# A change to a kernel

A Trainium2 kernel in Tile for eight cores. Each change is traced through the code before it is run; then its result is given, and at the end why.

## The inputs

From the reference program:

~~~python
D_MODEL = 1024
BATCH = 1
SEQ = 1024
DEPTH = 2
N_META = 16
D_MIX = 1024
FOURIER_HEADS = 4
FOURIER_HEAD_DIM = 64
D_FOURIER = FOURIER_HEADS * FOURIER_HEAD_DIM
POOL_WINDOWS = (2, 4, 8, 16)
N_POOL_GROUPS = 4
POOL_GROUP_DIM = 64
D_POOL = N_POOL_GROUPS * POOL_GROUP_DIM
MLA_HEADS = 4
QK_NOPE_DIM = 128
QK_ROPE_DIM = 64
V_HEAD_DIM = 128
D_ATTN = MLA_HEADS * V_HEAD_DIM
Q_LORA_RANK = 384
KV_LORA_RANK = 256
ROPE_THETA = 10000.0
QUERY_BLOCK = 128
NORM_EPS = 1e-6
IN_SIZES = (D_FOURIER, D_FOURIER, D_POOL, D_POOL, Q_LORA_RANK, KV_LORA_RANK, QK_ROPE_DIM, D_ATTN)
D_IN = 2 * D_FOURIER + 2 * D_POOL + Q_LORA_RANK + KV_LORA_RANK + QK_ROPE_DIM + D_ATTN
kernel_name = "hymba_fnet_pool_mla_encoder"
_drawn_inputs = setup_float32
def setup_float32(seed: int = 0) -> dict:
    key = jax.random.key(0)
    ks = jax.random.split(key, 13)
    f32 = jnp.float32
    nrm = lambda k, shape, fan: jax.random.normal(k, shape, f32) * (fan ** -0.5)
    return {
        "x": jax.random.normal(ks[0], (BATCH, SEQ, D_MODEL), f32),
        "meta_tokens": jax.random.normal(ks[1], (N_META, D_MODEL), f32),
        "norm_w": 1.0 + 0.02 * jax.random.normal(ks[2], (DEPTH, D_MODEL), f32),
        "w_in": nrm(ks[3], (DEPTH, D_MODEL, D_IN), D_MODEL),
        "fourier_w": nrm(ks[4], (DEPTH, FOURIER_HEADS, FOURIER_HEAD_DIM, FOURIER_HEAD_DIM), FOURIER_HEAD_DIM),
        "pool_w": nrm(ks[5], (DEPTH, N_POOL_GROUPS, POOL_GROUP_DIM, POOL_GROUP_DIM), POOL_GROUP_DIM),
        "pool_scale": 1.0 + 0.02 * jax.random.normal(ks[6], (DEPTH, D_POOL), f32),
        "q_norm_w": 1.0 + 0.02 * jax.random.normal(ks[7], (DEPTH, Q_LORA_RANK), f32),
        "w_uq": nrm(ks[8], (DEPTH, Q_LORA_RANK, MLA_HEADS * (QK_NOPE_DIM + QK_ROPE_DIM)), Q_LORA_RANK),
        "kv_norm_w": 1.0 + 0.02 * jax.random.normal(ks[9], (DEPTH, KV_LORA_RANK), f32),
        "w_ukv": nrm(ks[10], (DEPTH, KV_LORA_RANK, MLA_HEADS * (QK_NOPE_DIM + V_HEAD_DIM)), KV_LORA_RANK),
        "w_out": nrm(ks[11], (DEPTH, D_MIX, D_MODEL), D_MIX),
        "final_norm_w": 1.0 + 0.02 * jax.random.normal(ks[12], (D_MODEL,), f32),
    }
def setup_float32(seed=0):
    import zlib
    import numpy as np
    out = dict(_drawn_inputs(seed))
    spreads = {}
    factors = {'norm_w': 4.224,
     'pool_scale': 7.785,
     'q_norm_w': 8.0,
     'kv_norm_w': 8.0,
     'final_norm_w': 2.888}
    for name, (base, spread) in spreads.items():
        noise = np.random.default_rng([zlib.crc32(name.encode()), seed]).standard_normal(out[name].shape)
        drawn = base * np.exp(spread * noise) if base else spread * noise
        out[name] = __import__('jax').numpy.asarray(drawn.astype(out[name].dtype))
    for name, factor in factors.items():
        out[name] = (out[name] * factor).astype(out[name].dtype)
    return out
def setup_inputs():
    return {k: jnp.asarray(v).astype(jnp.bfloat16) for k, v in setup_float32(0).items()}
~~~

## The kernel

This version passes the check below. Parts that the changes do not touch are left out, as marked.

~~~python
import numpy as np
import concourse.bass as bass
from concourse import mybir
F16 = mybir.dt.float16
F32 = mybir.dt.float32
BF = mybir.dt.bfloat16
AF = mybir.ActivationFunctionType
ALU = mybir.AluOpType
AX = mybir.AxisListType.X
G8 = [list(range(8))]
P = 128
NM = 16
N1 = 144
L = 1040
KD = 8
EPS = 1e-6
SCALE = 192.0 ** -0.5
OUT_S = 8.0
H_S = 1.0 / 16.0
MR = P - NM
GRP = [(0, 1, 2), (3, 4, 5), (6, 7)]
def input_shard_spec():
    return {"x": (None, ("core_a", "core_b", "hbm"), None)}
# ... lines 24 to 26 left out
    cs = np.zeros((8, P, N1), np.float64)
# ... lines 28 to 73 left out
def kernel(tc, ins, outs):
    nc = tc.nc
    tab_np, cs_np, band_np, misc_np = _tables()
    tab_d = nc.inline_tensor(tab_np, name="dft_tab")
    cs_d = nc.inline_tensor(cs_np, name="rope_tab")
    band_d = nc.inline_tensor(band_np, name="band_tab")
    misc_d = nc.inline_tensor(misc_np, name="misc_tab")
    from contextlib import ExitStack
    with ExitStack() as es:
        es.enter_context(tc.manual_schedule(engines={mybir.EngineType.PE, mybir.EngineType.SP, mybir.EngineType.DVE, mybir.EngineType.Activation}))
        Body(es, tc, ins, outs, tab_d, cs_d, band_d, misc_d).run()
class Body:
    def __init__(self, es, tc, ins, outs, tab_d, cs_d, band_d, misc_d):
        self.tc, self.nc, self.ins, self.outs = tc, tc.nc, ins, outs
        self.tab_d, self.cs_d, self.band_d, self.misc_d = tab_d, cs_d, band_d, misc_d
        self.cp = es.enter_context(tc.sbuf_pool(name="const", bufs=1))
        self.wp = es.enter_context(tc.sbuf_pool(name="work", bufs=1))
        self.ap = es.enter_context(tc.sbuf_pool(name="attn", bufs=2))
        self.pA = es.enter_context(tc.psum_pool(name="pA", bufs=2))
        self.pB = es.enter_context(tc.psum_pool(name="pB", bufs=4))
    def psA(self, shape, dt=F32, name="A"):
        return self.pA.tile(shape, dt, name=name, tag="A")
    def psB(self, shape, dt=F32, name="B"):
        return self.pB.tile(shape, dt, name=name, tag="B")
    def gated(self, gate, dma):
        if gate is not None:
            self.tc.add_manual_dep(
                dma.ins, gate.ins.name,
                mybir.DependencyInfo(mybir.DependencyClass.Sync, mybir.DependencyReason.DATA),
                reason="keep the gather ahead of this load on the DMA queues")
        return dma
    CH = [(1408, 1728), (1024, 1408), (0, 256), (512, 768), (1728, 2240), (256, 512), (768, 1024)]
    def load_chunk(self, l, i, gate=None):
        nc = self.nc
        a, b = self.CH[i]
        wi = self.ins["w_in"][l].rearrange("(k p) c -> p k c", p=P)
        t = self.cp.tile([P, KD, b - a], BF, name=f"w_in{l}_{a}", tag=f"w_in_{a}")
        self.w_in[l][(a, b)] = t
        self.gated(gate, nc.sync.dma_start(out=t[:], in_=wi[:, :, a:b]))
    def w(self, l, a, n=P):
        for (lo, hi), t in self.w_in[l].items():
            if lo <= a and a + n <= hi:
                return t[:, :, a - lo:a - lo + n]
    def load_early(self, l):
        nc, cp, ins = self.nc, self.cp, self.ins
        self.load_chunk(l, 0)
        t = cp.tile([P, 2, 4, 256], BF, name=f"w_ukv{l}")
        self.w_ukv.append(t)
        nc.sync.dma_start(out=t[:], in_=ins["w_ukv"][l].rearrange("(k p) (h c) -> p k h c", p=P, h=4))
        self.load_chunk(l, 1)
        t = cp.tile([P, 3, 4, 192], BF, name=f"w_uq{l}")
        self.w_uq.append(t)
        nc.sync.dma_start(out=t[:], in_=ins["w_uq"][l].rearrange("(k p) (h c) -> p k h c", p=P, h=4))
        self.load_chunk(l, 2)
        self.load_chunk(l, 3)
    def load_late(self, l, gate):
        nc, cp, ins = self.nc, self.cp, self.ins
        pid = self.pid
        if l == 0:
            self.gated(gate, nc.sync.dma_start(out=self.tab[:], in_=self.tab_d[bass.ds(pid * P, P), :].rearrange("p (r c) -> p r c", r=9)))
        for i in (4, 5, 6):
            self.load_chunk(l, i, gate)
        for b in range(2):
            for nm, t in (("fourier_w", self.fw_raw[l]), ("pool_w", self.pw_bd[l])):
                src = ins[nm][l].rearrange("(j b) c d -> b c j d", b=2)
                self.gated(gate, nc.sync.dma_start(out=t[64 * b:64 * b + 64, :, 64 * b:64 * b + 64], in_=src[b]))
        if l == 0:
            self.gated(gate, nc.sync.dma_start(out=self.band[:], in_=self.band_d[bass.ds(pid * P, P), :].rearrange("p (g r c) -> p g r c", g=4, r=3)))
        t = cp.tile([P, KD, 1024], BF, name=f"w_out{l}")
        self.w_out.append(t)
        wo = ins["w_out"][l].rearrange("(k p) c -> p k c", p=P)
        self.gated(gate, nc.sync.dma_start(out=t[:, 0:4], in_=wo[:, 0:4]))
        self.gated(gate, nc.sync.dma_start(out=t[:, 4:8], in_=wo[:, 4:8]))
    def run(self):
        tc, nc, cp, wp, ap, ins = self.tc, self.nc, self.cp, self.wp, self.ap, self.ins
        self.w_in = [{}, {}]
        self.w_ukv, self.w_uq, self.w_out = [], [], []
        self.fw_raw = [cp.tile([P, 2, P], BF, name=f"fw{l}") for l in range(2)]
        self.pw_bd = [cp.tile([P, 2, P], BF, name=f"pw{l}") for l in range(2)]
        x_sb = cp.tile([P, 1024], BF, name="x_sb")
        m_sb = cp.tile([P, 1024], BF, name="m_sb")
        vec = cp.tile([32, P], BF, name="vec")
        self.misc = misc = cp.tile([P, 5, P], F16, name="misc")
        self.cs = cs = cp.tile([P, N1], F32, name="cs")
        self.tab = cp.tile([P, 9, 2 * N1], F16, name="tab")
        self.band = cp.tile([P, 4, 3, N1], F16, name="band")
        ones_bf = self.ones_bf = cp.tile([P, P], BF, name="ones_bf")
        nc.vector.memset(ones_bf[:], 1.0)
        nc.vector.memset(m_sb[:], 0.0)
        eps1 = self.eps1 = cp.tile([P, 1], F32, name="eps1")
        nc.gpsimd.memset(eps1[:], EPS * H_S * H_S)
        eps2 = cp.tile([P, 1], F32, name="eps2")
# ... lines 166 to 181 left out
        def warm(n):
            wt = self.psA([P, P], name="warm")
            for i in range(n):
                nc.tensor.matmul(wt[:], ones_bf[:], ones_bf[:], start=True, stop=True)
        warm(24)
        ident = self.ident = misc[:, 0, :]
        self.dup64 = misc[:, 3, :]
        identb = self.identb = cp.tile([P, P], BF, name="identb")
        nc.vector.tensor_copy(identb[:], ident)
        self.ident_h = ident_h = cp.tile([P, P], F16, name="ident_h")
        nc.gpsimd.tensor_scalar(ident_h[:], ident, 1.0 / (H_S * OUT_S), None, op0=ALU.mult)
        self.zeros = cp.tile([P, P], F16, name="zeros")
        nc.gpsimd.memset(self.zeros[:], 0.0)
        self.Pr = [cp.tile([P, 9 * P], F16, name=f"Pr{i}") for i in range(3)]
        for t in self.Pr:
            nc.gpsimd.memset(t[:, 1024:1024 + MR], 0.0)
        self.qmz = cp.tile([P, 4, P], F16, name="qmz")
        nc.gpsimd.memset(self.qmz[:], 0.0)
        self.qrm = cp.tile([P, P], F16, name="qrm")
# ... lines 201 to 203 left out
        vcol = cp.tile([P, 32], F32, name="vcol")
        nc.vector.tensor_copy(vcol[:, :30], pv[:, :30])
        self.qnw = [vcol[:, 16:19], vcol[:, 19:22]]
        self.kvnw = [vcol[:, 22:24], vcol[:, 24:26]]
        self.psc = cp.tile([P, 4], F32, name="psc")
        nc.vector.tensor_scalar(self.psc[:], vcol[:, 26:30], 1.0 / OUT_S, None, op0=ALU.mult)
        nws = cp.tile([P, 8], F32, name="nws")
# ... lines 211 to 213 left out
        for g, ds in enumerate(GRP):
# ... lines 215 to 219 left out
        self.hT, self.xnT, self.sqx = [], [], []
        self.new_stream(0)
        for g, ds in enumerate(GRP):
# ... lines 223 to 227 left out
        for g, ds in enumerate(GRP):
# ... lines 229 to 236 left out
        fs = cp.tile([P, 4], F32, name="fs")
        o_sb = cp.tile([P, 1024], BF, name="o_sb")
# ... lines 239 to 249 left out
    def new_stream(self, l):
        cp = self.cp
        self.hT.append(cp.tile([P, KD, N1], F16, name=f"hT{l}"))
        self.xnT.append(cp.tile([P, KD, N1], F16, name=f"xnT{l}", tag="xnT"))
        self.sqx.append(cp.tile([P, KD, N1], BF, name=f"sqx{l}", tag="sqx"))
    def norm_group(self, l, ps, ds):
        nc = self.nc
        h, x, sq = self.hT[l], self.xnT[l], self.sqx[l]
        sl = slice(ds[0], ds[-1] + 1)
        nc.vector.scalar_tensor_tensor(h[:, sl, :], ps, OUT_S * H_S, self.hT[0][:, sl, :], op0=ALU.mult, op1=ALU.add)
        for d in ds:
            if d % 3 == 2:
                nc.scalar.activation(x[:, d, :], h[:, d, :], AF.Copy, scale=self.nw[l][:, d:d + 1])
            else:
                nc.vector.tensor_scalar(x[:, d, :], h[:, d, :], self.nw[l][:, d:d + 1], None, op0=ALU.mult)
        nc.scalar.activation(sq[:, sl, :], h[:, sl, :], AF.Square)
    def prep_kr(self, l, eng):
        t = self.wp.tile([P, KD, P], BF, name=f"wkr2{l}")
        eng.tensor_copy(t[:, :, 0:64], self.w(l, 1664, 64))
        eng.tensor_copy(t[:, :, 64:96], self.w(l, 1696, 32))
        eng.tensor_copy(t[:, :, 96:128], self.w(l, 1664, 32))
        return t
    def prep_qr(self, l, eng):
        t = self.wp.tile([P, 3, 4, P], BF, name=f"wqr2{l}")
        w = self.w_uq[l]
        eng.tensor_copy(t[:, :, :, 0:64], w[:, :, :, 128:192])
        eng.tensor_copy(t[:, :, :, 64:96], w[:, :, :, 160:192])
        eng.tensor_copy(t[:, :, :, 96:128], w[:, :, :, 128:160])
        return t
    def layer(self, l):
        tc, nc, cp, wp, ap = self.tc, self.nc, self.cp, self.wp, self.ap
        NQ = N1 if l == 0 else P
        X = self.xnT[l]
        w_ukv, w_uq = self.w_ukv[l], self.w_uq[l]
        misc, cs, ident, ones_bf = self.misc, self.cs, self.ident, self.ones_bf
        psA, psB = self.psA, self.psB
        def proj(ps, lhs, n):
            for k in range(KD):
                nc.tensor.matmul(ps, lhs[:, k, :], X[:, k, :n], start=(k == 0), stop=(k == KD - 1))
        def rs(dst, src, tname):
            nc.scalar.activation(dst, src, AF.Ln)
            nc.scalar.activation(dst, dst, AF.Exp, scale=-0.5)
        sK = cp.tile([P, 5, P], F16, name=f"sK{l}")
        sV = cp.tile([P, 512], F16, name=f"sV{l}")
        sF = cp.tile([P, 288], F16, name=f"sF{l}")
        gK = cp.tile([P, 8, 640], F16, name=f"gK{l}", tag="gK")
        gV = cp.tile([P, 8, 512], F16, name=f"gV{l}", tag="gV")
        gF = cp.tile([P, 8, 288], F16, name=f"gF{l}", tag="gF")
        kM = wp.tile([P, 5, NM], F16, name="kM")
        mV = wp.tile([P, 512], F16, name="mV")
        wkr2 = self.prep_kr(l, nc.vector) if l == 0 else self.wkr2
        p0 = psB([P, 3, N1], name="p_kv")
        pq3 = psB([P, 3, N1], name="p_q")
        lk = [self.w(l, 1408), self.w(l, 1536), wkr2]
        lq = [self.w(l, 1024 + j * P) for j in range(3)]
        if l == 0:
            for j in range(2):
                proj(p0[:, j, :], lk[j], N1)
        else:
            for t in (p0, pq3):
                nc.tensor.matmul(t[:], self.zeros[:], self.hT[0][:, 0:3, :], start=True, stop=False)
            for k in range(KD):
                for j in range(3):
                    nc.tensor.matmul(p0[:, j, :], lk[j][:, k, :], X[:, k, :], start=False, stop=(k == KD - 1 and j == 2))
                for j in range(3):
                    nc.tensor.matmul(pq3[:, j, :NQ], lq[j][:, k, :], X[:, k, :NQ], start=False, stop=(k == KD - 1 and j == 2))
        sq = wp.tile([P, 2, N1], BF, name="sq")
        nc.scalar.activation(sq[:], p0[:, 0:2, :], AF.Square)
        pms = psB([P, 2, N1], name="pms")
        if l:
            for k in range(2):
                nc.tensor.matmul(pms[:, 1, :], ones_bf[:], sq[:, k, :], start=(k == 0), stop=(k == 1))
        for k in range(KD):
            nc.tensor.matmul(pms[:, 0, :], ones_bf[:], self.sqx[l][:, k, :], start=(k == 0), stop=(k == KD - 1))
        if l == 0:
            proj(p0[:, 2, :], wkr2[:], N1)
            for k in range(2):
                nc.tensor.matmul(pms[:, 1, :], ones_bf[:], sq[:, k, :], start=(k == 0), stop=(k == 1))
        R1 = wp.tile([P, N1], F32, name="R1")
        we = wp.tile([P, N1], F32, name="we")
        Tk = wp.tile([P, N1], F32, name="Tk")
        nc.vector.tensor_scalar(we[:], pms[:, 0, :], EPS / 1024.0, EPS * EPS * H_S * H_S, op0=ALU.mult, op1=ALU.add)
        nc.vector.scalar_tensor_tensor(Tk[:], pms[:, 1, :], 1.0 / 256.0, we[:], op0=ALU.mult, op1=ALU.add)
        nc.scalar.activation(R1[:], pms[:, 0, :], AF.Ln, scale=1.0 / 1024.0, bias=self.eps1[:])
        nc.scalar.activation(Tk[:], Tk[:], AF.Ln)
        nc.scalar.activation(R1[:], R1[:], AF.Exp, scale=-0.5)
        nc.scalar.activation(Tk[:], Tk[:], AF.Exp, scale=-0.5)
        csR = wp.tile([P, N1], F32, name="csR")
        nc.vector.tensor_tensor(csR[:], cs[:], R1[:], op=ALU.mult)
        ckn = wp.tile([P, 2, N1], F16, name="ckn")
        for ct in range(2):
            nc.vector.scalar_tensor_tensor(ckn[:, ct, :], p0[:, ct, :], self.kvnw[l][:, ct:ct + 1], Tk[:], op0=ALU.mult, op1=ALU.mult)
        krp = wp.tile([P, N1], F16, name="krp")
        nc.vector.tensor_tensor(krp[:], p0[:, 2, :], csR[:], op=ALU.mult)
        if l == 0:
            for j in range(3):
                proj(pq3[:, j, :NQ], lq[j], NQ)
        sqq = wp.tile([P, 3, N1], BF, name="sqq")
        nc.scalar.activation(sqq[:, :, :NQ], pq3[:, :, :NQ], AF.Square)
        psq = psB([P, N1], name="psq")
        for k in range(3):
            nc.tensor.matmul(psq[:, :NQ], ones_bf[:], sqq[:, k, :NQ], start=(k == 0), stop=(k == 2))
        pk = [psB([P, 3, N1], name="pk0"), psB([P, 2, N1], name="pk1")]
        for h in range(4):
            o = pk[h // 3][:, h % 3, :]
            for ct in range(2):
                nc.tensor.matmul(o, w_ukv[:, ct, h, 0:128], ckn[:, ct, :], start=(ct == 0), stop=(ct == 1))
        nc.tensor.matmul(pk[1][:, 1, :], self.dup64, krp[:], start=True, stop=True)
        nc.vector.tensor_copy(sK[:, 0:3, :], pk[0][:, :, 0:P])
        nc.scalar.copy(sK[:, 3:5, :], pk[1][:, :, 0:P])
        nc.scalar.copy(kM[:, 0:3, :], pk[0][:, :, P:N1])
        nc.vector.tensor_copy(kM[:, 3:5, :], pk[1][:, :, P:N1])
        pvv = psA([P, 2, 512], name="pvv")
        for m in range(2):
            for ct in range(2):
                nc.tensor.matmul(pvv[:, m, :], ckn[:, ct, m * NM:m * NM + P], w_ukv[:, ct, :, 128:256], start=(ct == 0), stop=(ct == 1))
        nc.scalar.copy(sV[:], pvv[:, 0, :])
        nc.vector.tensor_copy(mV[:], pvv[:, 1, :])
        with tc.collective(replica_groups=G8, shared_outs=[gK[:], gV[:], gF[:]], sems=3) as cc:
            incs = [cc.remote_dma_broadcast_einops(gK[:], sK[:].rearrange("p a b -> p (a b)"), remote_sem=cc.sems[0], repeat="R p f -> S p R f")]
            incs.append(cc.remote_dma_broadcast_einops(gV[:], sV[:], remote_sem=cc.sems[1], repeat="R p f -> S p R f"))
            Tq = wp.tile([P, N1], F32, name="Tq")
            nc.vector.scalar_tensor_tensor(Tq[:, :NQ], psq[:, :NQ], 1.0 / 384.0, we[:, :NQ], op0=ALU.mult, op1=ALU.add)
            rs(Tq[:, :NQ], Tq[:, :NQ], "tq")
            cqn = wp.tile([P, 3, N1], F16, name="cqn")
            for k in range(3):
                nc.vector.scalar_tensor_tensor(cqn[:, k, :NQ], pq3[:, k, :NQ], self.qnw[l][:, k:k + 1], Tq[:, :NQ], op0=ALU.mult, op1=ALU.mult)
            wqr2 = self.prep_qr(l, nc.vector) if l == 0 else self.wqr2
            uT = wp.tile([P, 4, N1], F16, name="uT")
            pf_ = psB([P, 2, N1], name="p_f")
            proj(pf_[:, 0, :], self.w(l, 0), N1)
            proj(pf_[:, 1, :], self.w(l, 128), N1)
            R1b = R1[:, None, :].to_broadcast([P, 2, N1])
            nc.vector.tensor_tensor(uT[:, 0:2, :], pf_[:], R1b, op=ALU.mult)
            qn = wp.tile([P, 4, N1], F16, name="qn")
            qr = wp.tile([P, 4, N1], F16, name="qr")
            for hp in range(2):
                pq = psB([P, 2, N1], name="pq")
                pr = psB([P, 2, N1], name="pr")
                for hh in range(2):
                    h = hp * 2 + hh
                    for k in range(3):
                        nc.tensor.matmul(pq[:, hh, :NQ], w_uq[:, k, h, 0:128], cqn[:, k, :NQ], start=(k == 0), stop=(k == 2))
                for hh in range(2):
                    h = hp * 2 + hh
                    for k in range(3):
                        nc.tensor.matmul(pr[:, hh, :NQ], wqr2[:, k, h, :], cqn[:, k, :NQ], start=(k == 0), stop=(k == 2))
                nc.scalar.copy(qn[:, hp * 2:hp * 2 + 2, :NQ], pq[:, :, :NQ])
                nc.vector.tensor_tensor(qr[:, hp * 2:hp * 2 + 2, :NQ], pr[:, :, :NQ], cs[:, None, :NQ].to_broadcast([P, 2, NQ]), op=ALU.mult)
            if l == 0:
                qmz, qrm = self.qmz, self.qrm
                for h in range(4):
                    nc.gpsimd.tensor_copy(qmz[:, h, 32 * h:32 * h + NM], qn[:, h, P:N1])
                nc.gpsimd.tensor_copy(qrm[:].rearrange("p (h n) -> p h n", h=4)[:, :, 0:NM], qr[:, :, P:N1])
            pp_ = psB([P, 2, N1], name="p_p")
            proj(pp_[:, 0, :], self.w(l, 512), N1)
            proj(pp_[:, 1, :], self.w(l, 640), N1)
            nc.vector.tensor_tensor(uT[:, 2:4, :], pp_[:], R1b, op=ALU.mult)
            ptk = psB([P, 2, 2, P], F16, name="ptk")
            for m in range(2):
                for j in range(2):
                    nc.tensor.transpose(ptk[:, m, j, :], uT[:, j, m * NM:m * NM + P], ident)
            fM = wp.tile([P, 256], F16, name="fM")
            gate = nc.scalar.copy(sF[:, 0:256], ptk[:, 0].rearrange("p a b -> p (a b)"))
            nc.vector.tensor_copy(fM[:], ptk[:, 1].rearrange("p a b -> p (a b)"))
            ed = sF[:, 256:288].rearrange("p (a e) -> p a e", a=2)
            nc.gpsimd.tensor_copy(ed[:, :, 0:8], uT[:, 2:4, 0:8])
            nc.gpsimd.tensor_copy(ed[:, :, 8:16], uT[:, 2:4, 120:128])
            incs.append(cc.remote_dma_broadcast_einops(gF[:], sF[:], remote_sem=cc.sems[2], repeat="R p f -> S p R f"))
            cc.wait_inc(cc.sems[0], incs[0], acquire=[gK[:]])
            cc.wait_inc(cc.sems[1], incs[1], acquire=[gV[:]])
            cc.wait_inc(cc.sems[2], incs[2], acquire=[gF[:]])
        ptok = wp.tile([P, 3, 256], F16, name="ptok")
        pp2 = psB([P, 2, 2, P], F16, name="pp2")
        for m in range(2):
            for j in range(2):
                nc.tensor.transpose(pp2[:, m, j, :], uT[:, 2 + j, m * NM:m * NM + P], ident)
        nc.vector.tensor_copy(ptok[:, 0:2, :], pp2[:].rearrange("p m a b -> p m (a b)"))
        if l == 0:
# ... lines 429 to 431 left out
        gT = cp.tile([P, 8, N1], F16, name=f"gT{l}", tag="gT")
        mix = cp.tile([P, 8, N1], F16, name=f"mix{l}", tag="mix")
        gcols = [1728, 1856, 1984, 2112, 256, 384, 768, 896]
        late = []
        def flush():
            while late:
                late.pop(0)()
        def gates(grp):
            flush()
            pg = psB([P, 3, N1], name="pg")
            n = len(grp)
            for j, gi in enumerate(grp):
                proj(pg[:, j, :NQ], self.w(l, gcols[gi]), NQ)
            sl = slice(grp[0], grp[-1] + 1)
            graw = ap.tile([P, 3, N1], F16, name="graw")
            gcl = ap.tile([P, 3, N1], F16, name="gcl")
            ge = ap.tile([P, 3, N1], F32, name="ge")
            nc.vector.tensor_tensor(graw[:, :n, :NQ], pg[:, :n, :NQ], R1[:, None, :NQ].to_broadcast([P, n, NQ]), op=ALU.mult)
            nc.vector.tensor_scalar(gcl[:, :n, :NQ], graw[:, :n, :NQ], -43.0, None, op0=ALU.max)
            nc.scalar.activation(ge[:, :n, :NQ], gcl[:, :n, :NQ], AF.Exp, scale=-1.0)
            nc.scalar.activation(ge[:, :n, :NQ], ge[:, :n, :NQ], AF.Ln, bias=1.0)
            nc.scalar.activation(gcl[:, :n, :NQ], ge[:, :n, :NQ], AF.Exp, scale=-1.0)
            late.append(lambda: nc.vector.tensor_tensor(gT[:, sl, :NQ], gcl[:, :n, :NQ], graw[:, :n, :NQ], op=ALU.mult))
        Zs = wp.tile([P, 2, 2, N1], F16, name="Zs")
        def fourier(ct):
            pz = psB([P, 2, N1], name="pz")
            for r in range(9):
                lhs = gF[:, r, ct * P:(ct + 1) * P] if r < 8 else fM[:, ct * P:(ct + 1) * P]
                rhs = self.tab[:, r, :].rearrange("p (a n) -> p a n", a=2)[:, :, :NQ]
                nc.tensor.matmul(pz[:, :, :NQ], lhs, rhs, start=(r == 0), stop=(r == 8))
            nc.vector.tensor_copy(Zs[:, ct, :, :NQ], pz[:, :, :NQ])
        def mixfp():
            nrm = 32.0 / np.sqrt(L * 64.0) / OUT_S
            fAB = wp.tile([P, 2, 2, P], F16, name="fAB")
# ... lines 466 to 469 left out
            nc.scalar.activation(fAB[:, 0], pab[:, 0], AF.Copy, scale=float(nrm))
            nc.scalar.activation(fAB[:, 1], pab[:, 1], AF.Copy, scale=float(-nrm))
            edc = wp.tile([P, 2, 8, 16], F16, name="edc")
            nc.gpsimd.tensor_copy(edc[:], gF[:, :, 256:288].rearrange("p r (a e) -> p a r e", a=2))
            ped = psB([P, 256], F16, name="ped")
            for j in range(2):
                nc.tensor.transpose(ped[:, j * P:(j + 1) * P], edc[:, j].rearrange("p r e -> p (r e)"), ident)
            nc.vector.tensor_copy(ptok[:, 2, :], ped[:])
            py = psB([P, 2, N1], name="py")
            for ct in range(2):
                nc.tensor.matmul(py[:, ct, :NQ], fAB[:, 0, ct, :], Zs[:, ct, 0, :NQ], start=True, stop=False)
                nc.tensor.matmul(py[:, ct, :NQ], fAB[:, 1, ct, :], Zs[:, ct, 1, :NQ], start=False, stop=True)
            nc.vector.tensor_tensor(mix[:, 0:2, :NQ], py[:, :, :NQ], gT[:, 4:6, :NQ], op=ALU.mult)
            pls = wp.tile([P, 2, N1], F16, name="pls")
            for j in range(2):
                pp = psB([P, 2, N1], name="pp")
                for b in range(2):
                    g = 2 * j + b
                    for i, blk in enumerate((0, 2, 1)):
                        nc.tensor.matmul(pp[:, b, :NQ], ptok[:, i, j * P:(j + 1) * P], self.band[:, g, blk, :NQ], start=(i == 0), stop=(i == 2))
                for b in range(2):
                    sl = slice(64 * b, 64 * b + 64)
                    nc.scalar.copy(pls[sl, j, :NQ], pp[sl, b, :NQ])
            pyp = psB([P, 2, N1], name="pyp")
            for j in range(2):
                nc.tensor.matmul(pyp[:, j, :NQ], self.pw_bd[l][:, j, :], pls[:, j, :NQ], start=True, stop=True)
                nc.vector.scalar_tensor_tensor(mix[:, 2 + j, :NQ], pyp[:, j, :NQ], self.psc[:, 2 * l + j:2 * l + j + 1], gT[:, 6 + j, :NQ], op0=ALU.mult, op1=ALU.mult)
        tiles = [0, 1, 4, 2, 3] if l == 0 else [0, 1, 2, 3]
        nt = len(tiles)
        def qside(h):
            if h < 4:
                return [(qn[:, h, 0:P], h), (qr[:, h, 0:P], 4)]
            return [(self.qmz[:, hh, :], hh) for hh in range(4)] + [(self.qrm[:], 4)]
        psm = psB([P, 5, NM], name="psm")
        for h in tiles:
            q = qside(h)
            for c, (a, kk) in enumerate(q):
                nc.tensor.matmul(psm[:, h, :], a, kM[:, kk, :], start=(c == 0), stop=(c == len(q) - 1))
        Sm = wp.tile([P, 5, NM], F32, name="Sm")
        nc.vector.tensor_copy(Sm[:, 0:nt, :], psm[:, 0:nt, :])
        mM = wp.tile([P, 5], F32, name="mM")
        nc.vector.reduce_max(mM[:, 0:nt], Sm[:, 0:nt, :], axis=AX)
        PTs, sms = {}, {}
        def score(i):
            h = tiles[i]
            q = qside(h)
            S = psA([P, 1024], name="S")
            for half in range(2):
                for c, (a, kk) in enumerate(q):
                    nc.tensor.matmul(S[:, half * 512:(half + 1) * 512], a, gK[:, half * 4:half * 4 + 4, kk * P:(kk + 1) * P], start=(c == 0), stop=(c == len(q) - 1))
            mx = ap.tile([P, 4], F32, name="mx")
            nc.vector.reduce_max(mx[:, 0:1], S[:, 0:512], axis=AX)
            nc.vector.tensor_scalar(mx[:, 1:2], mx[:, 0:1], mM[:, h:h + 1], None, op0=ALU.max)
            nc.vector.reduce_max(mx[:, 2:3], S[:, 512:1024], axis=AX)
            nc.vector.tensor_scalar(mx[:, 3:4], mx[:, 2:3], mx[:, 1:2], -SCALE, op0=ALU.max, op1=ALU.mult)
            Pr = self.Pr[i % 3]
            sm = ap.tile([P, 4], F32, name="sm")
            nc.scalar.activation(Pr[:, 0:1024], S[:], AF.Exp, bias=mx[:, 3:4], scale=SCALE, accum_out=sm[:, 1:2])
            nc.scalar.activation(Pr[:, 1024 + MR:], Sm[:, h, :], AF.Exp, bias=mx[:, 3:4], scale=SCALE, accum_out=sm[:, 0:1])
            sms[i] = sm
        def norm(i):
            sm, Pr = sms[i], self.Pr[i % 3]
            nc.vector.tensor_tensor(sm[:, 2:3], sm[:, 0:1], sm[:, 1:2], op=ALU.add)
            nc.vector.reciprocal(sm[:, 3:4], sm[:, 2:3])
            nc.vector.tensor_scalar(Pr[:], Pr[:], sm[:, 3:4], None, op0=ALU.mult)
        def transp(i):
            Pr = self.Pr[i % 3]
            PT = PTs[i] = ap.tile([P, 9, P], F16, name="PT")
            pa = psB([P, 4, P], F16, name="pTa")
            pb = psB([P, 5, P], F16, name="pTb")
            for r in range(9):
                o = pa[:, r, :] if r < 4 else pb[:, r - 4, :]
                nc.tensor.transpose(o, Pr[:, r * P:(r + 1) * P], ident)
            nc.vector.tensor_copy(PT[:, 0:4, :], pa[:])
            nc.vector.tensor_copy(PT[:, 4:9, :], pb[:])
        def pv_(i):
            h, PT = tiles[i], PTs[i]
            def vv(r, hh):
                return gV[:, r, hh * P:(hh + 1) * P] if r < 8 else mV[:, hh * P:(hh + 1) * P]
            if h < 4:
                po = psB([P, P], name="po")
                for r in range(9):
                    nc.tensor.matmul(po[:], vv(r, h), PT[:, r, :], start=(r == 0), stop=(r == 8))
                nc.vector.scalar_tensor_tensor(mix[:, 4 + h, 0:P], po[:], 1.0 / OUT_S, gT[:, h, 0:P], op0=ALU.mult, op1=ALU.mult)
            else:
                po = psB([P, 4, NM], name="pom")
                for hh in range(4):
                    for r in range(9):
                        nc.tensor.matmul(po[:, hh, :], vv(r, hh), PT[:, r, 32 * hh:32 * hh + NM], start=(r == 0), stop=(r == 8))
                nc.vector.scalar_tensor_tensor(mix[:, 4:8, P:N1], po[:], 1.0 / OUT_S, gT[:, 0:4, P:N1], op0=ALU.mult, op1=ALU.mult)
        if l == 0:
            def outproj(ks, last):
                if ks[0] == 0:
                    self.pho = psA([P, 2, 512], name="pho")
                    self.pho2 = psB([P, 2, N1], name="pho2")
                for g, ds in enumerate(GRP):
                    o = self.pho[:, g, 0:3 * N1].rearrange("p (a n) -> p a n", a=3) if g < 2 else self.pho2[:]
                    if ks[0] == 0:
                        nc.tensor.matmul(o, self.zeros[:], X[:, 0:len(ds), :], start=True, stop=False)
                    for j, d in enumerate(ds):
                        for k in ks:
                            nc.tensor.matmul(o[:, j, :], w_out[:, k, d * P:(d + 1) * P], mix[:, k, :], start=False, stop=(last and k == ks[-1] and j == len(ds) - 1))
                    if last:
                        self.norm_group(1, o, ds)
        else:
            def outproj(ks, last):
                if ks[0] == 0:
                    self.pf = psA([P, 1024], name="pfin")
                pf = self.pf
                for half in range(2):
                    sl = slice(half * 512, half * 512 + 512)
                    for k in ks:
                        nc.tensor.matmul(pf[:, sl], mix[:, k, 0:P], w_out[:, k, sl], start=(k == 0), stop=(last and k == ks[-1]))
                    if ks[0] == 0:
                        for dd in range(4):
                            d = half * 4 + dd
                            nc.tensor.matmul(pf[:, d * P:(d + 1) * P], self.hT[1][:, d, 0:P], self.ident_h[:], start=False, stop=False)
        F = [lambda: fourier(0), lambda: fourier(1), lambda: gates((0, 1, 2)), lambda: gates((3, 4, 5)), lambda: gates((6, 7)), mixfp]
        if l:
            F = F[2:5] + F[0:2] + F[5:]
        def fill(n=1):
            for _ in range(n):
                if F:
                    F.pop(0)()
        score(0)
        score(1)
        fill()
        norm(0)
        transp(0)
        fill()
        norm(1)
        fill()
        flush()
        pv_(0)
        for i in range(1, nt - 1):
            score(i + 1)
            transp(i)
            fill()
            norm(i + 1)
            flush()
            pv_(i)
        fill(6)
        flush()
        if l == 0:
            self.wkr2 = self.prep_kr(1, nc.gpsimd)
            self.wqr2 = self.prep_qr(1, nc.gpsimd)
            self.load_late(1, None)
            self.fnw = cp.tile([P, 1024], BF, name="fnw")
            nc.sync.dma_start(out=self.fnw[:], in_=self.ins["final_norm_w"][:].rearrange("(o d) -> o d", o=1).to_broadcast([P, 1024]))
            self.new_stream(1)
        outproj([0, 1, 2, 3] if l else [0, 1, 2, 3, 4, 5, 6], False)
        transp(nt - 1)
        if l:
            outproj([4, 5, 6], False)
        pv_(nt - 1)
        outproj([7], True)
~~~

## The check

Each version is built for the chip and then run in the instruction-level simulator with its race detector on. The run must end, and the outputs must be finite and agree with the reference within bounds. A version can fail by a data race, a semaphore race, a deadlock, NaN or inf, wrong values, a read of memory that it has not written, or a refusal by the build. The simulator fills memory that was never written with NaN and refuses most reads of bytes that still belong to an earlier tile. Tile gives a tile its slot at its first write; tiles of one tag take their slots in the order in which the code first writes them, while other ready work may be reordered; a deadlock over slots is found when the kernel is built.

## Change 1, to the kernel above

~~~diff
--- before.py
+++ after.py
@@ -102,7 +102,7 @@
                 mybir.DependencyInfo(mybir.DependencyClass.Sync, mybir.DependencyReason.DATA),
                 reason="keep the gather ahead of this load on the DMA queues")
         return dma
-    CH = [(1408, 1728), (1024, 1408), (0, 256), (512, 768), (1728, 2240), (256, 512), (768, 1024)]
+    CH = [(1408, 1728), (0, 256), (1024, 1408), (512, 768), (1728, 2240), (256, 512), (768, 1024)]
     def load_chunk(self, l, i, gate=None):
         nc = self.nc
         a, b = self.CH[i]
@@ -117,14 +117,14 @@
     def load_early(self, l):
         nc, cp, ins = self.nc, self.cp, self.ins
         self.load_chunk(l, 0)
+        self.load_chunk(l, 1)
         t = cp.tile([P, 2, 4, 256], BF, name=f"w_ukv{l}")
         self.w_ukv.append(t)
         nc.sync.dma_start(out=t[:], in_=ins["w_ukv"][l].rearrange("(k p) (h c) -> p k h c", p=P, h=4))
-        self.load_chunk(l, 1)
+        self.load_chunk(l, 2)
         t = cp.tile([P, 3, 4, 192], BF, name=f"w_uq{l}")
         self.w_uq.append(t)
         nc.sync.dma_start(out=t[:], in_=ins["w_uq"][l].rearrange("(k p) (h c) -> p k h c", p=P, h=4))
-        self.load_chunk(l, 2)
         self.load_chunk(l, 3)
     def load_late(self, l, gate):
         nc, cp, ins = self.nc, self.cp, self.ins
@@ -298,14 +298,42 @@
         kM = wp.tile([P, 5, NM], F16, name="kM")
         mV = wp.tile([P, 512], F16, name="mV")
         wkr2 = self.prep_kr(l, nc.vector) if l == 0 else self.wkr2
-        p0 = psB([P, 3, N1], name="p_kv")
-        pq3 = psB([P, 3, N1], name="p_q")
         lk = [self.w(l, 1408), self.w(l, 1536), wkr2]
         lq = [self.w(l, 1024 + j * P) for j in range(3)]
+        sq = wp.tile([P, 2, N1], BF, name="sq")
+        sqq = wp.tile([P, 3, N1], BF, name="sqq")
+        uT = wp.tile([P, 4, N1], F16, name="uT")
+        R1 = wp.tile([P, N1], F32, name="R1")
+        we = wp.tile([P, N1], F32, name="we")
+        Tk = wp.tile([P, N1], F32, name="Tk")
+        Tq = wp.tile([P, N1], F32, name="Tq")
+        csR = wp.tile([P, N1], F32, name="csR")
+        ckn = wp.tile([P, 2, N1], F16, name="ckn")
+        cqn = wp.tile([P, 3, N1], F16, name="cqn")
+        krp = wp.tile([P, N1], F16, name="krp")
+        R1b = R1[:, None, :].to_broadcast([P, 2, N1])
+        def stat(o, sqt, m, n):
+            for k in range(m):
+                nc.tensor.matmul(o, ones_bf[:], sqt[:, k, :n], start=(k == 0), stop=(k == m - 1))
+        def q_stats(src):
+            nc.vector.scalar_tensor_tensor(Tq[:, :NQ], src, 1.0 / 384.0, we[:, :NQ], op0=ALU.mult, op1=ALU.add)
+        def q_norm():
+            nc.scalar.activation(Tq[:, :NQ], Tq[:, :NQ], AF.Ln)
+            nc.scalar.activation(Tq[:, :NQ], Tq[:, :NQ], AF.Exp, scale=-0.5)
+            for k in range(3):
+                nc.vector.scalar_tensor_tensor(cqn[:, k, :NQ], pq3[:, k, :NQ], self.qnw[l][:, k:k + 1], Tq[:, :NQ], op0=ALU.mult, op1=ALU.mult)
+        p0 = psB([P, 3, N1], name="p_kv")
+        pfp = psA([P, 2, 512], name="pfp")
+        pf_, pp_ = [pfp[:, i, 0:2 * N1].rearrange("p (a n) -> p a n", a=2) for i in range(2)]
         if l == 0:
-            for j in range(2):
+            for j in range(3):
                 proj(p0[:, j, :], lk[j], N1)
+            nc.scalar.activation(sq[:], p0[:, 0:2, :], AF.Square)
+            pms = psB([P, 3, N1], name="pms")
+            stat(pms[:, 0, :], self.sqx[l], KD, N1)
+            stat(pms[:, 1, :], sq, 2, N1)
         else:
+            pq3 = psB([P, 3, N1], name="p_q")
             for t in (p0, pq3):
                 nc.tensor.matmul(t[:], self.zeros[:], self.hT[0][:, 0:3, :], start=True, stop=False)
             for k in range(KD):
@@ -313,98 +341,66 @@
                     nc.tensor.matmul(p0[:, j, :], lk[j][:, k, :], X[:, k, :], start=False, stop=(k == KD - 1 and j == 2))
                 for j in range(3):
                     nc.tensor.matmul(pq3[:, j, :NQ], lq[j][:, k, :], X[:, k, :NQ], start=False, stop=(k == KD - 1 and j == 2))
-        sq = wp.tile([P, 2, N1], BF, name="sq")
-        nc.scalar.activation(sq[:], p0[:, 0:2, :], AF.Square)
-        pms = psB([P, 2, N1], name="pms")
-        if l:
-            for k in range(2):
-                nc.tensor.matmul(pms[:, 1, :], ones_bf[:], sq[:, k, :], start=(k == 0), stop=(k == 1))
-        for k in range(KD):
-            nc.tensor.matmul(pms[:, 0, :], ones_bf[:], self.sqx[l][:, k, :], start=(k == 0), stop=(k == KD - 1))
-        if l == 0:
-            proj(p0[:, 2, :], wkr2[:], N1)
-            for k in range(2):
-                nc.tensor.matmul(pms[:, 1, :], ones_bf[:], sq[:, k, :], start=(k == 0), stop=(k == 1))
-        R1 = wp.tile([P, N1], F32, name="R1")
-        we = wp.tile([P, N1], F32, name="we")
-        Tk = wp.tile([P, N1], F32, name="Tk")
+            nc.scalar.activation(sq[:], p0[:, 0:2, :], AF.Square)
+            nc.scalar.activation(sqq[:, :, :NQ], pq3[:, :, :NQ], AF.Square)
+            pms = psB([P, 3, N1], name="pms")
+            stat(pms[:, 0, :], self.sqx[l], KD, N1)
+            stat(pms[:, 1, :], sq, 2, N1)
+            stat(pms[:, 2, :NQ], sqq, 3, NQ)
+        for j in range(2):
+            proj(pf_[:, j, :], self.w(l, j * P), N1)
         nc.vector.tensor_scalar(we[:], pms[:, 0, :], EPS / 1024.0, EPS * EPS * H_S * H_S, op0=ALU.mult, op1=ALU.add)
         nc.vector.scalar_tensor_tensor(Tk[:], pms[:, 1, :], 1.0 / 256.0, we[:], op0=ALU.mult, op1=ALU.add)
         nc.scalar.activation(R1[:], pms[:, 0, :], AF.Ln, scale=1.0 / 1024.0, bias=self.eps1[:])
         nc.scalar.activation(Tk[:], Tk[:], AF.Ln)
         nc.scalar.activation(R1[:], R1[:], AF.Exp, scale=-0.5)
         nc.scalar.activation(Tk[:], Tk[:], AF.Exp, scale=-0.5)
-        csR = wp.tile([P, N1], F32, name="csR")
+        if l:
+            q_stats(pms[:, 2, :NQ])
         nc.vector.tensor_tensor(csR[:], cs[:], R1[:], op=ALU.mult)
-        ckn = wp.tile([P, 2, N1], F16, name="ckn")
+        nc.vector.tensor_tensor(krp[:], p0[:, 2, :], csR[:], op=ALU.mult)
         for ct in range(2):
             nc.vector.scalar_tensor_tensor(ckn[:, ct, :], p0[:, ct, :], self.kvnw[l][:, ct:ct + 1], Tk[:], op0=ALU.mult, op1=ALU.mult)
-        krp = wp.tile([P, N1], F16, name="krp")
-        nc.vector.tensor_tensor(krp[:], p0[:, 2, :], csR[:], op=ALU.mult)
-        if l == 0:
-            for j in range(3):
-                proj(pq3[:, j, :NQ], lq[j], NQ)
-        sqq = wp.tile([P, 3, N1], BF, name="sqq")
-        nc.scalar.activation(sqq[:, :, :NQ], pq3[:, :, :NQ], AF.Square)
-        psq = psB([P, N1], name="psq")
-        for k in range(3):
-            nc.tensor.matmul(psq[:, :NQ], ones_bf[:], sqq[:, k, :NQ], start=(k == 0), stop=(k == 2))
+        if l:
+            for j in range(2):
+                proj(pp_[:, j, :], self.w(l, 512 + j * P), N1)
+            nc.vector.tensor_tensor(uT[:, 0:2, :], pf_, R1b, op=ALU.mult)
+            q_norm()
         pk = [psB([P, 3, N1], name="pk0"), psB([P, 2, N1], name="pk1")]
+        nc.tensor.matmul(pk[1][:, 1, :], self.dup64, krp[:], start=True, stop=True)
         for h in range(4):
             o = pk[h // 3][:, h % 3, :]
             for ct in range(2):
                 nc.tensor.matmul(o, w_ukv[:, ct, h, 0:128], ckn[:, ct, :], start=(ct == 0), stop=(ct == 1))
-        nc.tensor.matmul(pk[1][:, 1, :], self.dup64, krp[:], start=True, stop=True)
         nc.vector.tensor_copy(sK[:, 0:3, :], pk[0][:, :, 0:P])
         nc.scalar.copy(sK[:, 3:5, :], pk[1][:, :, 0:P])
-        nc.scalar.copy(kM[:, 0:3, :], pk[0][:, :, P:N1])
-        nc.vector.tensor_copy(kM[:, 3:5, :], pk[1][:, :, P:N1])
         pvv = psA([P, 2, 512], name="pvv")
         for m in range(2):
             for ct in range(2):
                 nc.tensor.matmul(pvv[:, m, :], ckn[:, ct, m * NM:m * NM + P], w_ukv[:, ct, :, 128:256], start=(ct == 0), stop=(ct == 1))
         nc.scalar.copy(sV[:], pvv[:, 0, :])
-        nc.vector.tensor_copy(mV[:], pvv[:, 1, :])
+        nc.vector.tensor_copy(kM[:, 0:3, :], pk[0][:, :, P:N1])
+        nc.vector.tensor_copy(kM[:, 3:5, :], pk[1][:, :, P:N1])
+        nc.scalar.copy(mV[:], pvv[:, 1, :])
         with tc.collective(replica_groups=G8, shared_outs=[gK[:], gV[:], gF[:]], sems=3) as cc:
             incs = [cc.remote_dma_broadcast_einops(gK[:], sK[:].rearrange("p a b -> p (a b)"), remote_sem=cc.sems[0], repeat="R p f -> S p R f")]
             incs.append(cc.remote_dma_broadcast_einops(gV[:], sV[:], remote_sem=cc.sems[1], repeat="R p f -> S p R f"))
-            Tq = wp.tile([P, N1], F32, name="Tq")
-            nc.vector.scalar_tensor_tensor(Tq[:, :NQ], psq[:, :NQ], 1.0 / 384.0, we[:, :NQ], op0=ALU.mult, op1=ALU.add)
-            rs(Tq[:, :NQ], Tq[:, :NQ], "tq")
-            cqn = wp.tile([P, 3, N1], F16, name="cqn")
-            for k in range(3):
-                nc.vector.scalar_tensor_tensor(cqn[:, k, :NQ], pq3[:, k, :NQ], self.qnw[l][:, k:k + 1], Tq[:, :NQ], op0=ALU.mult, op1=ALU.mult)
-            wqr2 = self.prep_qr(l, nc.vector) if l == 0 else self.wqr2
-            uT = wp.tile([P, 4, N1], F16, name="uT")
-            pf_ = psB([P, 2, N1], name="p_f")
-            proj(pf_[:, 0, :], self.w(l, 0), N1)
-            proj(pf_[:, 1, :], self.w(l, 128), N1)
-            R1b = R1[:, None, :].to_broadcast([P, 2, N1])
-            nc.vector.tensor_tensor(uT[:, 0:2, :], pf_[:], R1b, op=ALU.mult)
-            qn = wp.tile([P, 4, N1], F16, name="qn")
-            qr = wp.tile([P, 4, N1], F16, name="qr")
-            for hp in range(2):
-                pq = psB([P, 2, N1], name="pq")
-                pr = psB([P, 2, N1], name="pr")
-                for hh in range(2):
-                    h = hp * 2 + hh
-                    for k in range(3):
-                        nc.tensor.matmul(pq[:, hh, :NQ], w_uq[:, k, h, 0:128], cqn[:, k, :NQ], start=(k == 0), stop=(k == 2))
-                for hh in range(2):
-                    h = hp * 2 + hh
-                    for k in range(3):
-                        nc.tensor.matmul(pr[:, hh, :NQ], wqr2[:, k, h, :], cqn[:, k, :NQ], start=(k == 0), stop=(k == 2))
-                nc.scalar.copy(qn[:, hp * 2:hp * 2 + 2, :NQ], pq[:, :, :NQ])
-                nc.vector.tensor_tensor(qr[:, hp * 2:hp * 2 + 2, :NQ], pr[:, :, :NQ], cs[:, None, :NQ].to_broadcast([P, 2, NQ]), op=ALU.mult)
             if l == 0:
-                qmz, qrm = self.qmz, self.qrm
-                for h in range(4):
-                    nc.gpsimd.tensor_copy(qmz[:, h, 32 * h:32 * h + NM], qn[:, h, P:N1])
-                nc.gpsimd.tensor_copy(qrm[:].rearrange("p (h n) -> p h n", h=4)[:, :, 0:NM], qr[:, :, P:N1])
-            pp_ = psB([P, 2, N1], name="p_p")
-            proj(pp_[:, 0, :], self.w(l, 512), N1)
-            proj(pp_[:, 1, :], self.w(l, 640), N1)
-            nc.vector.tensor_tensor(uT[:, 2:4, :], pp_[:], R1b, op=ALU.mult)
+                pq3 = psB([P, 3, N1], name="p_q")
+                for j in range(3):
+                    proj(pq3[:, j, :NQ], lq[j], NQ)
+                nc.vector.tensor_tensor(uT[:, 0:2, :], pf_, R1b, op=ALU.mult)
+                nc.scalar.activation(sqq[:, :, :NQ], pq3[:, :, :NQ], AF.Square)
+                for j in range(2):
+                    proj(pp_[:, j, :], self.w(l, 512 + j * P), N1)
+                psq = psB([P, N1], name="psq")
+                stat(psq[:, :NQ], sqq, 3, NQ)
+                q_stats(psq[:, :NQ])
+                wqr2 = self.prep_qr(l, nc.vector)
+                q_norm()
+            else:
+                wqr2 = self.wqr2
+            nc.vector.tensor_tensor(uT[:, 2:4, :], pp_, R1b, op=ALU.mult)
             ptk = psB([P, 2, 2, P], F16, name="ptk")
             for m in range(2):
                 for j in range(2):
@@ -419,6 +415,26 @@
             cc.wait_inc(cc.sems[0], incs[0], acquire=[gK[:]])
             cc.wait_inc(cc.sems[1], incs[1], acquire=[gV[:]])
             cc.wait_inc(cc.sems[2], incs[2], acquire=[gF[:]])
+        qn = wp.tile([P, 4, N1], F16, name="qn")
+        qr = wp.tile([P, 4, N1], F16, name="qr")
+        for hp in range(2):
+            pq = psB([P, 2, N1], name="pq")
+            pr = psB([P, 2, N1], name="pr")
+            for hh in range(2):
+                h = hp * 2 + hh
+                for k in range(3):
+                    nc.tensor.matmul(pq[:, hh, :NQ], w_uq[:, k, h, 0:128], cqn[:, k, :NQ], start=(k == 0), stop=(k == 2))
+            for hh in range(2):
+                h = hp * 2 + hh
+                for k in range(3):
+                    nc.tensor.matmul(pr[:, hh, :NQ], wqr2[:, k, h, :], cqn[:, k, :NQ], start=(k == 0), stop=(k == 2))
+            nc.scalar.copy(qn[:, hp * 2:hp * 2 + 2, :NQ], pq[:, :, :NQ])
+            nc.vector.tensor_tensor(qr[:, hp * 2:hp * 2 + 2, :NQ], pr[:, :, :NQ], cs[:, None, :NQ].to_broadcast([P, 2, NQ]), op=ALU.mult)
+        if l == 0:
+            qmz, qrm = self.qmz, self.qrm
+            for h in range(4):
+                nc.gpsimd.tensor_copy(qmz[:, h, 32 * h:32 * h + NM], qn[:, h, P:N1])
+            nc.gpsimd.tensor_copy(qrm[:].rearrange("p (h n) -> p h n", h=4)[:, :, 0:NM], qr[:, :, P:N1])
         ptok = wp.tile([P, 3, 256], F16, name="ptok")
         pp2 = psB([P, 2, 2, P], F16, name="pp2")
         for m in range(2):
@@ -494,12 +510,21 @@
             for j in range(2):
                 nc.tensor.matmul(pyp[:, j, :NQ], self.pw_bd[l][:, j, :], pls[:, j, :NQ], start=True, stop=True)
                 nc.vector.scalar_tensor_tensor(mix[:, 2 + j, :NQ], pyp[:, j, :NQ], self.psc[:, 2 * l + j:2 * l + j + 1], gT[:, 6 + j, :NQ], op0=ALU.mult, op1=ALU.mult)
+        F = [lambda: fourier(0), lambda: gates((0, 1, 2)), lambda: gates((3, 4, 5)), lambda: fourier(1), lambda: gates((6, 7)), mixfp]
+        if l:
+            F = [F[1], F[2], F[4], F[0], F[3], F[5]]
+        def fill(n=1):
+            for _ in range(n):
+                if F:
+                    F.pop(0)()
         tiles = [0, 1, 4, 2, 3] if l == 0 else [0, 1, 2, 3]
         nt = len(tiles)
         def qside(h):
             if h < 4:
                 return [(qn[:, h, 0:P], h), (qr[:, h, 0:P], 4)]
             return [(self.qmz[:, hh, :], hh) for hh in range(4)] + [(self.qrm[:], 4)]
+        if l:
+            fill(2)
         psm = psB([P, 5, NM], name="psm")
         for h in tiles:
             q = qside(h)
@@ -541,7 +566,7 @@
                 o = pa[:, r, :] if r < 4 else pb[:, r - 4, :]
                 nc.tensor.transpose(o, Pr[:, r * P:(r + 1) * P], ident)
             nc.vector.tensor_copy(PT[:, 0:4, :], pa[:])
-            nc.vector.tensor_copy(PT[:, 4:9, :], pb[:])
+            nc.scalar.copy(PT[:, 4:9, :], pb[:])
         def pv_(i):
             h, PT = tiles[i], PTs[i]
             def vv(r, hh):
@@ -569,7 +594,9 @@
                     for j, d in enumerate(ds):
                         for k in ks:
                             nc.tensor.matmul(o[:, j, :], w_out[:, k, d * P:(d + 1) * P], mix[:, k, :], start=False, stop=(last and k == ks[-1] and j == len(ds) - 1))
-                    if last:
+                if last:
+                    for g, ds in enumerate(GRP):
+                        o = self.pho[:, g, 0:3 * N1].rearrange("p (a n) -> p a n", a=3) if g < 2 else self.pho2[:]
                         self.norm_group(1, o, ds)
         else:
             def outproj(ks, last):
@@ -584,30 +611,19 @@
                         for dd in range(4):
                             d = half * 4 + dd
                             nc.tensor.matmul(pf[:, d * P:(d + 1) * P], self.hT[1][:, d, 0:P], self.ident_h[:], start=False, stop=False)
-        F = [lambda: fourier(0), lambda: fourier(1), lambda: gates((0, 1, 2)), lambda: gates((3, 4, 5)), lambda: gates((6, 7)), mixfp]
-        if l:
-            F = F[2:5] + F[0:2] + F[5:]
-        def fill(n=1):
-            for _ in range(n):
-                if F:
-                    F.pop(0)()
         score(0)
         score(1)
         fill()
-        norm(0)
-        transp(0)
-        fill()
-        norm(1)
-        fill()
-        flush()
-        pv_(0)
-        for i in range(1, nt - 1):
-            score(i + 1)
+        for i in range(nt - 1):
+            norm(i)
+            if i + 2 < nt:
+                score(i + 2)
             transp(i)
             fill()
-            norm(i + 1)
             flush()
             pv_(i)
+        norm(nt - 1)
+        transp(nt - 1)
         fill(6)
         flush()
         if l == 0:
@@ -617,9 +633,6 @@
             self.fnw = cp.tile([P, 1024], BF, name="fnw")
             nc.sync.dma_start(out=self.fnw[:], in_=self.ins["final_norm_w"][:].rearrange("(o d) -> o d", o=1).to_broadcast([P, 1024]))
             self.new_stream(1)
-        outproj([0, 1, 2, 3] if l else [0, 1, 2, 3, 4, 5, 6], False)
-        transp(nt - 1)
-        if l:
-            outproj([4, 5, 6], False)
+        outproj([0, 1, 2, 3, 4, 5, 6], False)
         pv_(nt - 1)
         outproj([7], True)
~~~

### Trace

1. Hunks in order.
 - `CH` swaps entries 1 and 2, and `load_early` loads chunk 1 before `w_ukv` and chunk 2 before `w_uq`. SP queue, tags `w_in_0` and `w_in_1024`.
 - `layer` head: `sq, sqq, uT, R1, we, Tk, Tq, csR, ckn, cqn, krp` are declared early. Helpers `stat`, `q_stats`, `q_norm` are new. `pfp` is a tag A PSUM tile whose two banks hold `pf_` and `pp_`. `pms` grows to `[P, 3, N1]`, and `p_q` moves (layer 0: into the collective).
 - Middle: PE, ACT and DVE work is reordered, `psq` is layer 0 only, and the `kM`/`mV` copies change engine or place.
 - The `qn`/`qr` block moves behind the collective.
 - `F`/`fill` move up and change order; layer 1 calls `fill(2)` before `psm`.
 - `transp`: the second copy goes to ACT.
 - `outproj` of layer 0: `norm_group` moves into its own loop.
 - Tail: the score/norm/transp/pv loop is rewritten; layer 1 makes one `outproj([0..6])`.

2. Loads. Does every chunk still load once? `load_early` takes 0, 1, 2, 3 = 1408, 0, 1024, 512; `load_late` takes 4, 5, 6 = 1728, 256, 768. `w()` searches by column range, so index order does not reach it. `self.w(l, 512 + j * P)` falls in (512, 768), and `self.w(l, j * P)` in (0, 256). The calls of `load_early` are in omitted lines, but its set of tiles is unchanged.

3. Names. `q_norm` uses `pq3`, assigned after the `def`. It is a local of `layer`, assigned in the `else` branch for l=1 and inside the collective for l=0; both precede the call of `q_norm()`. `wqr2` gets a value on both branches before the `qn`/`qr` block. `R1b` is taken before `R1` is written, but it is only a view. Its first use, `uT[:, 0:2, :]`, comes after `nc.scalar.activation(R1[:], R1[:], AF.Exp, scale=-0.5)`. `rs` is simply unused. `fill(2)` runs after the definitions of `gates`, `flush` and `fill`.

4. PSUM extents. `pfp` `[P, 2, 512]` F32 is 4096 bytes, two banks; `pf_` is 288 columns of bank 0 and `pp_` 288 of bank 1. `pms` is 432 × 4 = 1728 bytes, one bank. Inside a bank the groups are sequential: `proj(pf_[:, 0])` ends before `proj(pf_[:, 1])` starts, and the three `stat` calls likewise. The Trainium skill's PSUM page says that a starting matmul clears bits over the bank and not data, so a finished row survives. The same holds for `pk[1]`, where `dup64` now fills row 1 before head 3 fills row 0: its single matmul is complete. Does layer 0 read the unwritten `pms[:, 2]`? Only `if l: q_stats(pms[:, 2, :NQ])` reads it, and layer 1 writes exactly `:NQ`.

5. Slots of tag B. With four engines in code order, a deadlock needs a first write whose slot is freed only by later code.
 - Layer 0: `p_kv`, `pms`, `pk0`, `pk1` fill four. The fifth, `p_q`, needs a slot that one of them has freed: the readers of `p_kv` (`sq` Square, `krp`, `ckn`) precede it. `psq` needs a second one: the readers of `pms` (`we`, `Tk` and the Ln into `R1`) precede too. `ptk` needs `pk0`: the `sK` and `kM` copies precede. Then `pq`, `pr`, the second `pq` and the second `pr` need four slots: those of `pk1` (read by the `kM` copy), `p_q` (last read by `cqn` in `q_norm`), `psq` and `ptk` (read by `gate` and `fM`) are all freed by earlier code.
 - Layer 1: `p_kv`, `p_q`, `pms`, `pk0`, then `pk1` as the fifth needs a freed slot: the `ckn` reads of `p_kv` precede. `q_norm` also precedes `pk`.
 No cycle.

6. Slots of tag A. `pfp` is live until `uT[:, 2:4, :]`, in the collective, and `pvv` until the `mV` copy. Only these two are live, and the pool has two. `S` of `score(0)` comes after both. In layer 1 `pfp` and `pvv` follow the last `S` and `pho` of layer 0, whose readers are Exp and `norm_group(1, ...)`, both earlier. At `score(2)` the freed tile is `S` of 0, read by its reductions and Exp before.

7. Data order in the projection part. Layer 0 writes all of `p0` before Square. `stat(pms[:, 1, :], sq, ...)` follows Square. `Tk` needs `we`; `krp` needs `csR`; `csR` needs `R1`; all stand in that order. `q_stats` needs `we`, written before in both layers. In layer 0 `psq` follows `sqq`, and `q_norm` follows `q_stats`. `qr` in layer 1 uses only `:NQ` = 128 columns, and `qside` reads `0:P`. No read precedes its writer.

8. Bank conflicts. DVE reads `pf_` while PE may write `pp_`: different banks. `pms` is read by DVE and ACT, and `pk1` by ACT then DVE. Tile serializes same-bank pairs of two engines within one tensor, and the Trainium skill's warning is about unsynchronised pairs. `pTa` and `pTb` are separate tiles, so separate banks, read by DVE and ACT. ACT reading F16 from PSUM and writing SBUF is legal under the PSUM page's access table.

9. Collective. The three broadcasts and three waits keep their semaphores and order. `gF`'s send needs `sF`: ptk, then `uT`, which stays before. Could the moved `qn` block be needed by a send? No: `sK`, `sV` and `sF` do not use `qn`. The moved `qmz`/`qrm` copies on GpSimd follow the waits, and the waits need only the sends of all cores, each of which precedes its own waits. No core waits for a peer's `qn`.

10. The loop, layer 0 (nt=5, tiles 0, 1, 4, 2, 3). `score(0)`, `score(1)`, fill = fourier(0).
 - i=0: `norm(0)`, `score(2)`, `transp(0)`, gates(0,1,2), flush, `pv_(0)` reads `gT[:, 0]`: written by the flush.
 - i=1: `norm(1)`, `score(3)`, `transp(1)`, gates(3,4,5), flush, `pv_(1)`.
 - i=2: `score(4)`, fourier(1), `pv_(2)` is the meta tile and reads `gT[:, 0:4, P:N1]`: heads 0–3 are flushed.
 - i=3: no score, gates(6,7), flush, `pv_(3)` for h=2.
 - Then `norm(4)`, `transp(4)`, fill(6) = mixfp with both Zs and `gT[:, 4:8]` present.

11. Rotations. `sm` has two buffers. Does `score(2)` need the slot of `sm` 0 before `norm(0)` has read it? `norm(i)` stands before `score(i + 2)`, which closes it for i = 0, 1, 2. `Pr[(i + 2) % 3]` at i=1 is `Pr[0]`, last read by `transp(0)`, earlier. The padding columns stay zero under scaling. `PT` has two buffers: `transp(4)` needs the one of 2, read by `pv_(2)`.

12. Layer 1 (nt=4). The list becomes gates 012, 345, 67, fourier 0, 1, mixfp. `fill(2)` runs two gates before `psm`; the second call flushes the first. The fill after `score(1)` runs gates 67, flushing 345. i=0: fourier(0), flush, `pv_(0)`; i=1: fourier(1); i=2: mixfp, `pv_(2)`. `graw`/`gcl` have two buffers and at most one pending multiply at a new gate, so the third gate finds a freed slot. `outproj([0..6])` reads mix 0–3 (mixfp) and 4–6 (h=0..2): all written. The `ident_h` matmuls follow k=0, which starts the whole bank.

13. `outproj` of layer 0 with `last`: `o` is rebuilt in the second loop for each g, same slices. k=7 is closed by `pv_(4)`, h=3. `pho2` stays live beside one `po`. `xnT1` takes the slot of `xnT0`, whose last reader is the zeros matmul in the first call, earlier.

14. Legality and space. No tile is added in SBUF; lifetimes change only within single-buffer tags. Of the lines left out, those of `run`, the `if l == 0:` lines before `gT`, and those of `mixfp` cannot be checked, but the names they can use (`gate`, `ptok`, `gF`, `fM`) are still there.

15. Forecast: no fault stands. The riskiest new access is the third `sm` tile in `score(i + 2)`, closed by `norm(i)` in front of it; next is `pfp` held across the collective beside `pvv`, closed by the `uT[:, 2:4, :]` read before the first `S`. The version should pass.

Verdict before the run: it passes the check (chance of passing: 88 in 100).

### Result

The version passed the check.

## Why change 1 passed

A near version read memory that it had not written, or went out of bounds:

~~~text
concourse.bass_interp.WorkerFailure: Worker process crashed during simulation: 1 (exit code 1), 2 (exit code 1), 3 (exit code 1), 4 (exit code 1), 5 (exit code 1), 6 (exit code 1), 7 (exit code 1), 8 (exit code 1)
Worker 1 raised RuntimeError: Attempt to read data for sbuf tensor gT0_527 (id: 75) accessed memory that's uninitialized
(The other workers' errors are in this exception's `raised`, and on stderr.)
~~~

From that version to this one:

~~~diff
--- before.py
+++ after.py
@@ -511,7 +511,7 @@
                 nc.tensor.matmul(pyp[:, j, :NQ], self.pw_bd[l][:, j, :], pls[:, j, :NQ], start=True, stop=True)
                 nc.vector.scalar_tensor_tensor(mix[:, 2 + j, :NQ], pyp[:, j, :NQ], self.psc[:, 2 * l + j:2 * l + j + 1], gT[:, 6 + j, :NQ], op0=ALU.mult, op1=ALU.mult)
-        F = [lambda: fourier(0), lambda: fourier(1), lambda: gates((0, 1, 2)), lambda: gates((3, 4, 5)), lambda: gates((6, 7)), mixfp]
+        F = [lambda: fourier(0), lambda: gates((0, 1, 2)), lambda: gates((3, 4, 5)), lambda: fourier(1), lambda: gates((6, 7)), mixfp]
         if l:
-            F = F[2:5] + F[0:2] + F[5:]
+            F = [F[1], F[2], F[4], F[0], F[3], F[5]]
         def fill(n=1):
             for _ in range(n):
~~~

The easiest break is in layer 0, where each `pv_(i)` multiplies by a `gT` slice that a gate must already have written. The rewritten loop runs one `fill()` before it and one per trip. So in trip i=0 only the first two entries of `F` have run when `pv_(0)` reads `gT[:, h, 0:P]` with h = 0.

The line that keeps this right is `F = [lambda: fourier(0), lambda: gates((0, 1, 2)), lambda: gates((3, 4, 5)), lambda: fourier(1), lambda: gates((6, 7)), mixfp]`. Trip 0 queues the multiply for `gT` rows 0 to 2 and `flush()` issues it. Trip 1 adds rows 3 to 5, so the meta tile in trip 2 finds rows 0 to 3.

The near version had `fourier(1)` second. Its trip 0 filled with that, `late` was empty, and `pv_(0)` read a `gT` row nobody had written. The message names `gT0_527` as uninitialized; it does not name the reader, but in the printed code `pv_(0)` is the only reader that meets a `gT` row not yet written. The layer 1 lists of the two versions come out in the same order. In layer 0 of the kernel before the change, three fills preceded `pv_(0)`, the third being `gates((0, 1, 2))`.

The rule used here, that this read of unwritten `gT` memory is refused, comes from the message; the order comes from the code.

On a chip. No chip run of this version is shown, and a pass in the simulator leaves that open.

The trace in hindsight. The forecast was right. Step 10 decided it: it runs the layer 0 loop and closes trip 0 with "gates(0,1,2), flush, `pv_(0)` reads `gT[:, 0]`: written by the flush", the very access that failed in the near version. Step 5 has two tiles in the wrong order: the `dup64` matmul now writes `pk1` before any head writes `pk0`, so `pk1` takes its slot first, and `pk0` is the fifth tile in layer 1; the readers of `p_kv`, `pk0` and `pk1` still come early enough, so its conclusion holds. Step 14 is wrong that lifetimes change only within single-buffer tags: the rewritten loop also changes those of `sm` and `PT`, which have two buffers, as step 11 itself treats them. Step 15 ranks the third `sm` tile and `pfp` as riskiest; the near run shows the `gT` order was one edit from failing. Step 2 rests on the left-out calls of `load_early`, and step 14 names the left-out parts of `run`, `mixfp` and the `if l == 0:` lines; the pass settles these doubts for the simulator only.

To carry over. When a loop that drains a list of deferred work is rewritten, count the fills and flushes before each consumer and check that the entry writing its operand has run by then, in every layer's order of the list.
